# A change to a kernel

A Trainium2 kernel in raw Bass. Each change is traced through the code before it is run; then its result is given, and at the end why.

## The inputs

From the reference program:

~~~python
D_MODEL = 1024
BATCH = 1
SEQ = 256
DEPTH = 1
D_MIX = D_MODEL
N_HEADS_A = 8
HEAD_DIM_A = 64
DIL_CONFIGS = ((128, 1), (512, 4), (2048, 16))
Q_BLOCK = 128
N_HEADS_B = 8
QK_NOPE = 64
QK_ROPE = 32
V_DIM = 64
Q_LORA = 384
KV_LORA = 256
ROPE_BASE = 10000.0
D_FF = 2816
CONV_WIDTH = 3
EPS = 1e-6
NEG = -1e30
WIDTH_A = N_HEADS_A * HEAD_DIM_A
WIDTH_B = N_HEADS_B * V_DIM
IN_SIZES = (WIDTH_A, WIDTH_A, WIDTH_A, Q_LORA, KV_LORA, QK_ROPE)
D_IN = sum(IN_SIZES)
SPLIT_POINTS = tuple(int(v) for v in np.cumsum(IN_SIZES)[:-1])
DEPTH_2 = 4
N_MIXERS = 3
GRID_W = 64
CONV_WIDTH_2 = 31
NAT_HEADS = 16
NAT_HEAD_DIM = D_MODEL // NAT_HEADS
NAT_MAX_KH = 8
NAT_KW = 16
RET_HEADS = 4
RET_KEY_DIM = D_MODEL // RET_HEADS
RET_VAL_DIM = 2 * RET_KEY_DIM
RET_CHUNK = 128
RET_ROPE_BASE = 10000.0
FFN_DIM = ((8 * D_MODEL // 3 + 127) // 128) * 128
FFN_CONV_WIDTH = 3
N_CONV_LAYERS = (DEPTH_2 + 2) // 3
N_NAT_LAYERS = (DEPTH_2 + 1) // 3
N_RET_LAYERS = DEPTH_2 // 3
def setup_inputs(seed=0):
    out = dict(first_inputs(seed))
    for name, value in second_inputs(seed + 1).items():
        if name != "x":
            out[name + "_2"] = value
    return out
def setup_inputs(seed=0):
    import zlib
    import numpy as np
    out = dict(_drawn_inputs(seed))
    spreads = {}
    factors = {'norm1_g_2': 3.119,
     'norm2_g_2': 2.817,
     'conv_b_in_2': 4.588,
     'conv_ln_g_2': 4.291,
     'conv_ln_b_2': 4.737,
     'nat_q_norm_g_2': 8.0,
     'nat_k_norm_g_2': 8.0,
     'nat_rpb_2': 27.493,
     'ret_gn_g_2': 23.667,
     'ffn_dw_b_2': 2.773}
    for name, (base, spread) in spreads.items():
        noise = np.random.default_rng([zlib.crc32(name.encode()), seed]).standard_normal(out[name].shape)
        drawn = base * np.exp(spread * noise) if base else spread * noise
        out[name] = __import__('jax').numpy.asarray(drawn.astype(out[name].dtype))
    for name, factor in factors.items():
        out[name] = (out[name] * factor).astype(out[name].dtype)
    return out
~~~

## The kernel

This version passes the check below. Parts that the changes do not touch are left out, as marked.

~~~python
import math
import numpy as np
import concourse.bass as bass
from concourse import mybir
from collections import Counter
from contextlib import ExitStack
F32 = mybir.dt.float32
F32R = mybir.dt.float32r
ACT = mybir.ActivationFunctionType
ALU = mybir.AluOpType
AX = mybir.AxisListType
P = 128
S = 256
# ... lines 14 to 16 left out
RING = 3
FF = 2816
FT = FF // P
EPS = 1e-6
NEG = -1e30
HA, HDA = 8, 64
HB, NOPE, ROPE = 8, 64, 32
SCALE_B = (NOPE + ROPE) ** -0.5
# ... lines 25 to 30 stand in the diff
PADC = CW // 2
PERIOD = 272
N_FREQ = PERIOD // 2
REST = N_FREQ - P
GROUP = 256
# ... lines 36 to 48 left out
    at, off = {}, 0
# ... lines 50 to 54 left out
        at[name] = off
        off += n
    return at, off
def pre_gain(name, t):
    if name == "mix":
        return "norm_mix_pre", t
    if name == "ffn0":
        return "norm_ffn_pre", t
    if name.startswith("ffn"):
        return "norm2_g_2", DT * (int(name[3:]) - 1) + t
    return "norm1_g_2", DT * ("conv0", "nat", "ret", "conv1").index(name) + t
def const_layout():
    at, off = {}, 0
    for name, n in (("ident", P), ("ones", P), ("half_ones", P), ("rope_cos", S), ("rope_sin", S),
                    ("rot_cos", S), ("rot_sin", S), ("fwd", 2 * S), ("bwd", 2 * S)):
        at[name] = off
# ... lines 71 to 73 left out
    at, n = const_layout()
# ... lines 75 to 99 left out
        for at, part in ((0, re), (REST, im), (32, swapped_im), (32 + REST, swapped_re)):
# ... lines 101 to 119 left out
def dilated_bias():
# ... lines 121 to 125 left out
    log_count = np.where(count > 0, np.log(np.maximum(count, 1)), NEG)
    out = np.empty((P, HA, 2, S), np.float32)
    for h in range(HA):
        slope = 2.0 ** (-8.0 * (h + 1) / HA)
# ... lines 130 to 142 stand in the diff
def build_program(nc, wstream, x_in, params_in, gains_in, consts_in, bias_in, window_in, taps_in, conv_rows_in,
# ... lines 144 to 160 left out
    with ExitStack() as ctx:
        def sb(name, shape, dt=F32):
            return ctx.enter_context(nc.sbuf_tensor(name, shape, dt))
        def sem(name):
            return ctx.enter_context(nc.semaphore(name))
# ... lines 166 to 169 left out
        h_hi = sb("h_hi", [P, 16, S], F32R)
        h_lo = sb("h_lo", [P, 16, S], F32R)
# ... lines 172 to 178 left out
        rs_row = sb("rs_row", [P, S])
# ... lines 180 to 182 left out
        y_v = sb("y_v", [P, 4])
        y_r = sb("y_r", [P, 4])
        y_t = sb("y_t", [P, 4])
        eps_a = sb("eps_a", [P, 2])
        ss = sb("ss", [P, 4])
# ... lines 188 to 199 stand in the diff
        DOWN0 = 3
        ORDER = (0, 2, 1, 3)
        raw_full = [sem(f"raw_full{i}") for i in range(RING)]
        bias_full = [sem(f"bias_full{i}") for i in range(4)]
# ... lines 204 to 212 left out
        root_diag, row_sum, row_done = sem("root_diag"), sem("row_sum"), sem("row_done")
# ... lines 214 to 218 left out
        hn_done, hhi_done, hlo_done = sem("hn_done"), sem("hhi_done"), sem("hlo_done")
        evac_done = sem("evac_done")
        sum_ready = sem("sum_ready")
        lin_done, taps_done, gelu_done = sem("lin_done"), sem("taps_done"), sem("gelu_done")
# ... lines 223 to 228 stand in the diff
        waved = sem("waved")
# ... lines 230 to 246 left out
        def pcol(name, i=0):
            return par[:, PA[name] + i:PA[name] + i + 1]
# ... lines 249 to 254 left out
        def turn_bank(n):
            return bank[DOWN0 + ORDER[n]]
# ... lines 257 to 275 left out
        def value_banks(name, c):
# ... lines 277 to 282 stand in the diff
            at = slice(8 + 2 * (g % 2), 10 + 2 * (g % 2))
            return flat(h_hi[:, at, :]), flat(h_lo[:, at, :])
        half_ones_r = h_hi[:, 12, 0:P]
        def turn_bank_conv(n):
            return bank[(0, 1, 2, 7)[n]]
        def region(off, *dims):
            n = int(np.prod(dims))
            assert off + n <= ARENA, (off, n)
            v = arena[:, off:off + n]
            if len(dims) == 2:
                v = v.rearrange("p (a b) -> p a b", a=dims[0])
            return v
        sc_buf = region(0, 3, 512)
        pt_buf = region(1536, 2, 512)
        y_tok = region(2560, 2, D)
        A0 = 4608
        qk_a = region(A0, 8, S)
        v_a = region(A0 + 2048, 2, HA * VW)
        lat = region(A0 + 3088, 6, S)
        q_b = region(A0 + 4624, HB, S)
        k_b = region(A0 + 6672, HB, S)
        v_b = region(A0 + 8720, 2, HB * VW)
        rope_t = region(A0 + 9760, 2, 512)
# ... lines 306 to 312 stand in the diff
        xs = region(2560, 2, D)
        glu_in = region(0, 2, 512)
        glu_out = region(1024, 2, GROUP)
        wave = region(1536, 2, 512)
        y_conv = region(2560, 2, D)
# ... lines 318 to 336 left out
        def bias_slot(h):
            return bias_a[:, h % 4, :] if h % 4 < 2 else flat(lat[:, 2 * (h % 4) - 4:2 * (h % 4) - 2, :])
        def has_bias(g):
            return g < HA or g >= HA + HB
        def bias_count(g):
            return g + 1 if g < HA else g + 1 - HB
        def y_bank(group, j):
            return bank[4 + 2 * (group % 2) + j]
# ... lines 345 to 381 left out
        def _(pool):
# ... lines 383 to 397 left out
            def ones_columns(v):
                for j in range(2):
# ... lines 400 to 408 stand in the diff
                for at in range(0, HALF if first_half else widths[c], piece):
                    part = slice(at, at + piece)
                    last = nc.gpsimd.tensor_tensor(w_lo[:, c % RING, part], raw[:, c % RING, part],
                                                   w_hi[:, c % RING, part].bitcast(F32), ALU.subtract)
                last.then_inc(first_lows if first_half else lo_done, 1)
            pool.wait_ge(consts_loaded, 32)
            pool.wait_ge(tables_loaded, 32)
            for name in stages:
# ... lines 417 to 422 stand in the diff
                        if h == 2:
                            pool.wait_ge(hlo_done, DT + 5)
                        if h >= 4:
                            pool.wait_ge(biased, bias_count(h - 4))
                        pool.dma_start(bias_slot(h), bias_in[:, h * 512:(h + 1) * 512]).then_inc(bias_full[h % 4], 16)
                    for c in (17, 18, 19):
                        low_parts(c0 + c, 512)
                    pool.wait_ge(hlo_done, 2 * DT + 5)
# ... lines 431 to 436 left out
                if name == "nat":
                    if c0 == 0:
                        bias_table()
                    for n in range(8):
                        g = k["sq"]
                        hi, lo = sq_parts(g)
# ... lines 443 to 448 stand in the diff
                    k["conv"] += 1
                    pool.wait_ge(wave_lo, 9 * k["conv"])
                    low_parts(c0 + 10, 256, first_half=True)
                if name == "ret":
                    for c in range(8):
                        dst = (k_r if c % 2 else q_r)[:, 2 * (c // 2):2 * (c // 2) + 2, :]
# ... lines 455 to 470 left out
        def _(act):
# ... lines 472 to 502 left out
            def split_h(tiles, silu=None):
                for i, t in enumerate(tiles):
                    act.wait_ge(hn_done, k["hn"] + 1)
                    h = hn[:, k["slot"] % 2, :]
                    if silu:
                        nc.scalar.activation(h, h, ACT.Silu, bias=silu(i)).then_inc(silu_done, 1)
                        k["silu"] += 1
                        act.wait_ge(silu_done, k["silu"])
                    nc.scalar.activation(h_hi[:, t, :], h, ACT.Copy).then_inc(hhi_done, 1)
                    k["hn"] += 1
                    k["slot"] += 1
            def evac(c, dst, src, scale=1.0):
# ... lines 515 to 521 stand in the diff
                        act.wait_ge(wide_half, k["wide"])
                    else:
                        act.wait_ge(chunk_used, c + 2)
                    to, values = dst[:, j, :], (banks[j] if banks else bank[(c + j) % 3])[:, :]
                    if heads is not None:
# ... lines 527 to 533 stand in the diff
                k["evac"] += 2
            def tables_of(func):
                nc.scalar.activation(unread[:, k["unread"]:k["unread"] + 1], hn[:, 0, 0:1] if not k["unread"] else cc("ones", P)[:, 0:1],
                                     func, bias=0.0 if k["unread"] else 1.0)
                k["unread"] += 1
            def token_root():
                k["v"] += 1
                act.wait_ge(v_ready, k["v"])
                nc.scalar.activation(tok_y[:, :], tok_v[:, :], ACT.Abs_reciprocal_sqrt).then_inc(ars_done, 1)
            def x_squares(pieces):
                for n in pieces:
                    q = ORDER[n]
                    if k["x"]:
                        act.wait_ge(x_ready, k["x"] - 3 + n)
# ... lines 548 to 554 stand in the diff
                    act.wait_ge(idle_set, 1)
                    tables_of(ACT.Abs_reciprocal_sqrt)
                    act.wait_ge(consts_loaded, 32)
                else:
                    x_squares((0, 1))
                for n in range(4):
# ... lines 561 to 568 stand in the diff
                        nc.scalar.activation(w_hi[:, 0, quarter], raw[:, 0, quarter], ACT.Copy).then_inc(half_hi, 1)
                if c0 == 0:
                    act.wait_ge(raw_full[0], 16)
                    nc.scalar.activation(w_hi[:, 0, HALF:CH], raw[:, 0, HALF:CH], ACT.Copy).then_inc(hi_done, 1)
                    act.wait_ge(raw_full[1], 16)
                    nc.scalar.activation(w_hi[:, 1, 0:HALF], raw[:, 1, 0:HALF], ACT.Copy).then_inc(half_hi, 1)
                    nc.scalar.activation(w_hi[:, 1, HALF:CH], raw[:, 1, HALF:CH], ACT.Copy).then_inc(hi_done, 1)
                    x_squares((0, 1))
                x_squares((2, 3))
                token_root()
                split_hi(c0 + 2)
                if then:
                    then()
                if not by_row:
# ... lines 583 to 589 stand in the diff
                    if n < 3:
                        act.wait_ge(sum_ready, k["whole"] + n + 1)
                    else:
# ... lines 593 to 599 stand in the diff
                    if n < 16:
                        act.wait_ge(max_done, g + 1)
                        if not has_bias(g):
# ... lines 603 to 610 stand in the diff
                        last_values()
                    if n > 0 and n - 1 not in dve_copies:
# ... lines 613 to 619 stand in the diff
                    if n in extra:
                        extra[n]()
                k["heads"] += 16
            def turned_hi(group, gain):
                k["y_turned"] += 1
                act.wait_ge(y_turned, k["y_turned"])
                src = y_bank(group, 1)
# ... lines 627 to 633 stand in the diff
            def y_squares(cols, at, group, last=False):
                if at:
                    act.wait_ge(y_squared, at)
                for j in range(2):
                    act.wait_ge(yev_done, 2 * group + 1 + (j if last else 1))
# ... lines 639 to 673 left out
            for name in stages:
                c0 = first_chunk[name]
                def decay_functions():
                    nc.scalar.activation(dec[:, 0, :], par[:, PA["ret_log2_inv_decay_2"]:PA["ret_log2_inv_decay_2"] + 8],
                                         ACT.Exp, scale=-math.log(2.0)).then_inc(dec_a, 1)
                    act.wait_ge(dec_v, 1)
                    nc.scalar.activation(dec[:, 2, :], dec[:, 1, :], ACT.Ln).then_inc(dec_a, 1)
# ... lines 681 to 687 stand in the diff
                        if c not in (0, 3, 4):
# ... lines 689 to 827 left out
                elif name == "nat":
                    nc.scalar.activation(half_ones_r, cc("half_ones", P), ACT.Copy).then_inc(half_set, 1)
                    for c in range(12):
                        if 0 < c < 11:
                            split_hi(c0 + c + 2)
                        if c < 8:
                            evac(c0 + c, pair(qk_n, c), bank[(c0 + c) % 3][:, :])
                            squares([(pair(qk_n, c), 512, evac_done, k["evac"])])
                            g = k["sq"] - 1
                            act.wait_ge(sq_done, g + 1)
                            nc.scalar.activation(sq_parts(g)[0], sq[:, g % 2, :], ACT.Copy).then_inc(sq_hi_done, 1)
# ... lines 839 to 848 stand in the diff
                elif name == "ret":
# ... lines 850 to 891 left out
        def _(dve):
# ... lines 893 to 973 left out
            def newton_steps():
# ... lines 975 to 980 left out
                dve.wait_ge(newton, k["newton"] + 2)
# ... lines 982 to 994 stand in the diff
                        nc.vector.tensor_tensor(w_lo[:, 0, part], raw[:, 0, part], w_hi[:, 0, part].bitcast(F32), ALU.subtract)\
                                 .then_inc(half_lo if n < 2 else lo_done, 1)
                k["hlo"] += 8
                if c0 == 0:
                    for part, ready, made in ((slice(0, HALF), (half_hi, 3), half_lo), (slice(HALF, CH), (hi_done, 2), lo_done)):
                        dve.wait_ge(*ready)
                        nc.vector.tensor_tensor(w_lo[:, 1, part], raw[:, 1, part], w_hi[:, 1, part].bitcast(F32), ALU.subtract)\
                                 .then_inc(made, 1)
                else:
                    split_lo(c0 + 1, second=True)
                token_root()
                if not by_row:
                    split_lo(c0 + 2)
                    return
                for j in range(2):
                    d = hn[:, 0, j * P:(j + 1) * P]
                    if squared:
                        nc.vector.tensor_scalar(d, cc("ident", P), tok_v[:, j:j + 1], EPS, ALU.mult, ALU.mult).then_inc(root_diag, 1)
                    else:
                        nc.vector.tensor_scalar(d, cc("ident", P), tok_y[:, j:j + 1], None, ALU.mult).then_inc(root_diag, 1)
                split_lo(c0 + 2)
                if then:
                    then()
                k["row"] += 1
                dve.wait_ge(row_done, k["row"])
# ... lines 1020 to 1032 left out
            def post(eps=None):
# ... lines 1034 to 1042 left out
                def add(n):
                    q = ORDER[n]
                    dve.wait_ge(post_step, step0 + n + 1)
                    nc.vector.scalar_tensor_tensor(x_piece(q), xs_piece(q), tok_y[:, q // 2:q // 2 + 1], x_piece(q),
                                                   ALU.mult, ALU.add).then_inc(x_ready, 1)
# ... lines 1048 to 1050 left out
                add(0)
                add(1)
                add(2)
                weighted(3)
# ... lines 1055 to 1085 stand in the diff
                        dve.wait_ge(score_done, g + 1)
                    if g >= 2:
                        dve.wait_ge(exp_done, g - 1)
# ... lines 1089 to 1108 left out
            def y_evac(group):
# ... lines 1110 to 1113 left out
                for j in range(2):
                    y = by_head(y_bank(group, j)[:, 0:4 * VW])[:, :, 0:NHD]
                    dve.wait_ge(z_done, 2 * group + j + 1)
                    nc.vector.tensor_tensor(y_tok[:, j, (group % 4) * S:(group % 4 + 1) * S].rearrange("p (h w) -> p h w", w=NHD), y,
                                            z_inv[:, group % 2, j, :].unsqueeze(2).broadcast_to([P, 4, NHD]), ALU.mult)\
                             .then_inc(yev_done, 1)
            def turned_lo(group, gain):
                src = y_bank(group, 1)
                k["hhi"] += 2
                k["hlo"] += 2
                dve.wait_ge(hhi_done, k["hhi"])
# ... lines 1125 to 1131 stand in the diff
                    ins.then_inc(hlo_done, 1)
            def ffn(index, c0, gain):
# ... lines 1134 to 1141 left out
                def taps(t, a):
                    for n in range(4):
                        w = n % 2
                        src, dst = up_n[:, a, w * S:(w + 1) * S], lin[:, a, w * S:(w + 1) * S]
# ... lines 1146 to 1206 left out
            for name in stages:
                c0 = first_chunk[name]
                def gain(t, name=name):
                    return pcol(*pre_gain(name, t))
                if name == "mix":
# ... lines 1212 to 1266 left out
                    def ratio_of_roots():
# ... lines 1268 to 1279 left out
                        nc.vector.scalar_tensor_tensor(y_r[:, :], y_t[:, :], 1.5, y_r[:, :], ALU.add, ALU.mult).then_inc(newton, 1)
                        dve.wait_ge(newton, k["newton"] + 4)
                        nc.vector.tensor_tensor(y_t[:, 0:2], y_r[:, 0:2], y_v[:, 0:2], ALU.mult).then_inc(newton, 1)
                        dve.wait_ge(newton, k["newton"] + 5)
# ... lines 1284 to 1290 stand in the diff
                    for j in range(2):
                        y = y_tok[:, j, 512:1024]
                        nc.vector.tensor_scalar(y, y, y_t[:, 2 + j:3 + j], None, ALU.mult).then_inc(y_scaled, 1)
                    for n in range(2):
                        k["hhi"] += 2
                        k["hlo"] += 2
                        dve.wait_ge(hhi_done, k["hhi"])
# ... lines 1298 to 1312 left out
                elif name.startswith("conv"):
# ... lines 1314 to 1441 left out
                    for t in range(8):
# ... lines 1443 to 1445 left out
                        nc.vector.tensor_tensor(h_lo[:, t, :], h_conv[:, t, :], h_hi[:, t, :].bitcast(F32), ALU.subtract)\
                                 .then_inc(hlo_done, 1)
                        if t == 1:
                            dve.wait_ge(first_lows, k["conv"])
# ... lines 1450 to 1453 left out
                    for c in range(13, 16):
# ... lines 1455 to 1465 stand in the diff
                            gain = pcol("nat_q_norm_g_2" if c <= 4 else "nat_k_norm_g_2")
# ... lines 1467 to 1475 stand in the diff
                    residual_sums(c0 + 15)
                elif name == "ret":
                    P_, W_, L_, D_, R_, E_, M_, G_ = (dec[:, n, :] for n in range(8))
                    def decay_constants():
                        dve.wait_ge(dec_a, 1)
                        nc.vector.tensor_scalar(W_, P_, -1.0, 1.0, ALU.mult, ALU.add).then_inc(dec_v, 1)
# ... lines 1482 to 1601 left out
        def _(pe):
# ... lines 1603 to 1619 left out
            def root_row():
                k["row"] += 1
                pe.wait_ge(root_diag, 2 * k["row"])
                if k["stat"]:
                    pe.wait_ge(stat_read, k["stat"])
                nc.tensor.matmul(stat[:, 0:S], ones, hn[:, 0, :], start=True, stop=True).then_inc(row_sum, 1)
# ... lines 1626 to 1719 left out
            def score_pair(scores, g):
                g0 = k["heads"]
                for e in (g, g + 1):
                    if e >= 2:
                        pe.wait_ge(*((biased, bias_count(e - 2)) if has_bias(e - 2) else (exp_done, e - 1)))
                for j in range(2):
                    for e in (g, g + 1):
                        q, key = scores(e - g0, j)
                        ins = nc.tensor.matmul(bank[e % 2][:, j * S:(j + 1) * S], q, key, start=True, stop=True)
                        if j:
                            ins.then_inc(score_done, 1)
# ... lines 1731 to 1741 left out
                def transpose(g):
                    pe.wait_ge(exp_done, g + 1)
                    if g >= 2:
                        pe.wait_ge(pt_copied[g % 2], g // 2)
                    for kt in range(2):
                        for j in range(2):
                            last = nc.tensor.transpose(bank[2 + g % 2][:, kt * S + j * P:kt * S + (j + 1) * P],
                                                       sc_buf[:, g % 3, j * S + kt * P:j * S + (kt + 1) * P], ident)
                    last.then_inc(pt_done, 1)
# ... lines 1751 to 1774 left out
            def turn_outputs(group, dst, ready):
                pe.wait_ge(*ready)
                for t in range(2):
                    for j in range(2):
                        at = (2 * group + t) * P
                        last = nc.tensor.transpose(dst[:, t * S + j * P:t * S + (j + 1) * P], y_tok[:, j, at:at + P], ident)
                last.then_inc(y_turned, 1)
# ... lines 1782 to 1812 left out
            for name in stages:
# ... lines 1814 to 1873 left out
                elif name.startswith("conv"):
# ... lines 1875 to 1937 left out
                    for n in range(4):
                        pe.wait_ge(y_normal, 8 * (k["conv"] - 1) + 2 * n + 2)
                        for t in (2 * n, 2 * n + 1):
                            for i in range(2):
                                at = (t % 2) * S + i * P
                                last = nc.tensor.transpose(turn_bank_conv(n)[:, at:at + P], y_norm[:, i, t * P:(t + 1) * P], ident)
# ... lines 1944 to 1946 left out
                elif name == "nat":
                    def split_sum(n):
                        hi, lo = sq_parts(k["sq"])
                        k["sq"] += 1
                        if k["stat"]:
                            pe.wait_ge(stat_read, k["stat"])
                        pe.wait_ge(half_set, 1)
                        pe.wait_ge(sq_lo_done, n + 1)
# ... lines 1955 to 1973 stand in the diff
                            split_sum(c - 1)
                    k["hlo"] += 8
# ... lines 1976 to 1982 stand in the diff
                    k["hlo"] += 8
                elif name == "ret":
                    for c in range(24):
                        free = (rot_v, 2 * (c - 3) + 2) if c < 11 else (evac_done, e0 + c - 10)
                        if c < 8:
                            feature_chunk(c0 + c, wait_h=k["hlo"] if c == 0 else None, free=free if c >= 3 else None,
                                          between=root_row if c == 1 else None)
# ... lines 1990 to 2051 left out
    at = 0
    def put(*blocks):
        nonlocal at
        flat = np.concatenate([b.reshape(P, -1) for b in blocks], 1)
# ... lines 2056 to 2065 left out
        flat = split_columns(w, cols)
# ... lines 2067 to 2134 left out
    at, n = param_layout()
# ... lines 2136 to 2148 left out
    bias = np.concatenate([a["conv_b"], a["ffn_dw_b_2"]]).reshape(5, 1, 2, FT, P)
# ... lines 2150 to 2158 left out
def lay_out(inputs, stages=ALL_STAGES):
    a = {name: np.asarray(v) for name, v in inputs.items()}
    return {
        "wstream": pack_weights(a, stages),
        "x_in": np.ascontiguousarray(a["x"][0].reshape(2, P, D)),
        "params": pack_params(a),
# ... lines 2165 to 2171 stand in the diff
def declare(nc, arrays, stages=ALL_STAGES):
# ... lines 2173 to 2183 left out
~~~

## The check

Each version is built for the chip and then run in the instruction-level simulator with its race detector on. The run must end, and the outputs must be finite and agree with the reference within bounds. A version can fail by a data race, a semaphore race, a deadlock, NaN or inf, wrong values, a read of memory that it has not written, or a refusal by the build. The simulator fills memory that was never written with NaN and refuses most reads of bytes that still belong to an earlier tile.

## Change 1, to the kernel above

~~~diff
--- before.py
+++ after.py
@@ -25,6 +25,8 @@
 QL, KL = 384, 256
 NH, NHD = 16, 64
 GW, KW = 64, 16
+ROWS = S // GW
+WINDOWS = (0, 32, 96, 128)
 VW = NHD + 1
 RH, RKD, RVD = 4, 256, 512
 CW = 31
@@ -130,13 +132,22 @@
         out[:, h] = (-slope * dist + log_count).reshape(2, P, S).transpose(1, 0, 2)
     return out.reshape(P, -1)
 def window_bias(rpb):
-    col = np.arange(GW)
+    token = np.arange(S)
+    col, row = token // ROWS, token % ROWS
     start = np.clip(col - KW // 2, 0, GW - KW)
-    inside = (col[None, :] >= start[:, None]) & (col[None, :] < start[:, None] + KW)
-    at = np.clip(col[None, :] - col[:, None] + KW - 1, 0, 2 * KW - 2)
-    out = np.empty((2, GW, NH, 6, GW), np.float32)
-    for r in range(2):
-        out[r] = np.where(inside[None, None], rpb[:, 5 - r:11 - r][:, :, at], np.float32(NEG)).transpose(2, 0, 1, 3)
+    out = np.empty((P, NH, 2, P), np.float32)
+    for b, first in enumerate(WINDOWS):
+        q, key = np.arange(64 * b, 64 * b + 64)[:, None], np.arange(first, first + P)[None, :]
+        inside = (col[key] >= start[q]) & (col[key] < start[q] + KW)
+        at = np.clip(col[key] - col[q] + KW - 1, 0, 2 * KW - 2)
+        values = np.where(inside[None], rpb[:, row[key] - row[q] + 7, at], np.float32(NEG))
+        out[64 * (b % 2):64 * (b % 2) + 64, :, b // 2] = values.transpose(1, 0, 2)
+    return out.reshape(P, -1)
+def by_column_order():
+    out = np.zeros((P, 2, 2, P), np.float32)
+    to = np.arange(S)
+    of = (to % ROWS) * GW + to // ROWS
+    out[of % P, of // P, to // P, to % P] = 1.0
     return out.reshape(P, -1)
 def load_widths(name):
     return [CH] * len(chunk_widths(name)) if name.startswith("conv") else chunk_widths(name)
@@ -188,12 +199,13 @@
         tok_v = sb("tok_v", [P, 2])
         tok_y = sb("tok_y", [P, 2])
         tok_t = sb("tok_t", [P, 2])
+        tok_n = sb("tok_n", [P, 2])
         y_st = sb("y_st", [P, 2, 4, 6])
         unread = sb("unread", [P, 16])
         y_mv = sb("y_mv", [P, 2, 2])
         r_mv = sb("r_mv", [P, RH, 2, 2])
         r_v, r_y, r_t, r_b = (sb(n, [P, RH, 2]) for n in ("r_v", "r_y", "r_t", "r_b"))
-        ARENA = 16928
+        ARENA = 16960
         arena = sb("arena", [P, ARENA])
         bank = [ctx.enter_context(nc.psum_tensor(f"bank{i}", [P, 512], F32)) for i in range(8)]
         stat = bank[7]
@@ -223,6 +235,7 @@
         prod_done, uhi_done, ulo_done = sem("prod_done"), sem("uhi_done"), sem("ulo_done")
         score_done, biased, exp_done = sem("score_done"), sem("biased"), sem("exp_done")
         max_done, z_done, y_turned, y_scaled = sem("max_done"), sem("z_done"), sem("y_turned"), sem("y_scaled")
+        order_loaded, tok_moved, tok_kept, windows_loaded = (sem(n) for n in ("order_loaded", "tok_moved", "tok_kept", "windows_loaded"))
         pt_copied, y_squared, ones_set = [sem("pt_even"), sem("pt_odd")], sem("y_squared"), sem("ones_set")
         pt_done, pv_done, yev_done = sem("pt_done"), sem("pv_done"), sem("yev_done")
         rope_step, post_step, nq_done = sem("rope_step"), sem("post_step"), sem("nq_done")
@@ -277,6 +290,16 @@
             return (bank[4], bank[5]) if name == "mix" or c == 8 else (bank[6], bank[7])
         def glu_bank(g, t):
             return bank[(2 * g + t) % 3]
+        def by_column(view):
+            return view.rearrange("p (r c) -> p c r", r=ROWS)
+        def columns_of(view):
+            return view.rearrange("p (c r) -> p c r", r=ROWS)
+        def by_row_again(view):
+            return view.rearrange("p (c r) -> p r c", r=ROWS)
+        def rows_of(view):
+            return view.rearrange("p (r c) -> p r c", r=ROWS)
+        def window_values(h, b):
+            return (v_n[:, 0, :], v_w[:, 0, :], v_w[:, 1, :], v_n[:, 1, :])[b][:, h * VW:(h + 1) * VW]
         def flat(view):
             return view.rearrange("p a b -> p (a b)")
         def sq_parts(g):
@@ -306,7 +329,9 @@
         bias_a = region(A0 + 10784, 2, 512)
         qk_n = region(A0, 16, S)
         v_n = region(A0 + 4096, 2, NH * VW)
-        t_n = region(A0 + 6176, NH * 6 * GW)
+        t_n = region(A0 + 6176, NH * S)
+        v_w = region(A0 + 6176 + NH * S, 2, NH * VW)
+        order_n = region(A0 + 6176 + NH * S, 4, P)
         lin = region(0, 2, 512)
         up_n = region(1536, 2, 512)
         u32 = region(1024, 2, S)
@@ -400,9 +425,15 @@
                     nc.gpsimd.memset(by_head(v[:, j, :])[:, :, NHD:VW], 1.0).then_inc(ones_set, 1)
             def bias_table():
                 ones_columns(v_n)
+                pool.dma_start(flat(order_n), window_in[:, NH * S:]).then_inc(order_loaded, 16)
                 for n in range(4):
-                    part = slice(n * NH * 6 * GW // 4, (n + 1) * NH * 6 * GW // 4)
+                    part = slice(n * NH * S // 4, (n + 1) * NH * S // 4)
                     pool.dma_start(t_n[:, part], window_in[:, part]).then_inc(rpb_loaded, 16)
+            def windows(first_head):
+                cols = slice(first_head * VW, (first_head + 8) * VW)
+                for w, cut in enumerate((96, 32)):
+                    pool.dma_start(v_w[0:cut, w, cols], v_n[P - cut:P, 0, cols]).then_inc(windows_loaded, 16)
+                    pool.dma_start(v_w[cut:P, w, cols], v_n[0:P - cut, 1, cols]).then_inc(windows_loaded, 16)
             def low_parts(c, piece, first_half=False):
                 pool.wait_ge(hi_done, c + 1)
                 pool.wait_ge(lo_done, c)
@@ -417,6 +448,7 @@
                 c0 = first_chunk[name]
                 if name == "mix":
                     k["sq"] += 3
+                    k["evac"] += 8
                     ones_columns(v_a)
                     ones_columns(v_b)
                     for h in range(HA):
@@ -443,6 +475,11 @@
                         pool.wait_ge(sq_hi_done, n + 1)
                         nc.gpsimd.tensor_tensor(lo, sq[:, g % 2, :], hi.bitcast(F32), ALU.subtract).then_inc(sq_lo_done, 1)
                         k["sq"] += 1
+                    pool.wait_ge(ones_set, 6)
+                    pool.wait_ge(evac_done, k["evac"] + 10)
+                    windows(0)
+                    pool.wait_ge(evac_done, k["evac"] + 12)
+                    windows(8)
                     for c in (13, 14):
                         low_parts(c0 + c, 512)
                 if name.startswith("conv"):
@@ -515,7 +552,7 @@
                 act.wait_ge(chunk_used, c + 1)
                 nc.scalar.activation(dst, src, ACT.Copy, scale=scale).then_inc(evac_done, 1)
                 k["evac"] += 1
-            def value_evac(c, dst, scaled=True, heads=None, func=ACT.Copy, banks=None):
+            def value_evac(c, dst, scaled=True, heads=None, func=ACT.Copy, banks=None, roots=tok_y):
                 for j in range(2):
                     if j == 0:
                         k["wide"] += 1
@@ -527,7 +564,7 @@
                         to = by_head(to)[:, heads:heads + 8, 0:NHD]
                         values = values.rearrange("p (h w) -> p h w", w=NHD)
                     if scaled:
-                        ins = nc.scalar.activation(to, values, func, scale=tok_y[:, j:j + 1])
+                        ins = nc.scalar.activation(to, values, func, scale=roots[:, j:j + 1])
                     else:
                         ins = nc.scalar.activation(to, values, ACT.Copy)
                     ins.then_inc(evac_done, 1)
@@ -548,7 +585,7 @@
                     else:
                         act.wait_ge(x_loaded, 16)
                     nc.scalar.activation(xs_piece(q), x_piece(q), ACT.Square, accum_out=sum_at(q)).then_inc(piece_sq, 1)
-            def prenorm(c0, gain, by_row=True, then=None):
+            def prenorm(c0, gain, by_row=True, then=None, columns=False):
                 if c0:
                     split_hi(c0 + 1, second=True)
                 if c0 == 0:
@@ -561,8 +598,10 @@
                     k["turned"] += 1
                     act.wait_ge(turned, k["turned"])
                     for t in (2 * n, 2 * n + 1):
-                        nc.scalar.activation(h_hi[:, t, :], turn_bank(n)[:, (t % 2) * S:(t % 2 + 1) * S], ACT.Identity,
-                                             scale=gain(t)).then_inc(hhi_done, 1)
+                        src, dst = turn_bank(n)[:, (t % 2) * S:(t % 2 + 1) * S], h_hi[:, t, :]
+                        if columns:
+                            src, dst = by_column(src), columns_of(dst)
+                        nc.scalar.activation(dst, src, ACT.Identity, scale=gain(t)).then_inc(hhi_done, 1)
                     if c0 == 0 and n < 2:
                         quarter = slice(n * QUARTER, (n + 1) * QUARTER)
                         act.wait_ge(quarter_full[n], 16)
@@ -583,7 +622,10 @@
                     return
                 k["row"] += 1
                 act.wait_ge(row_sum, k["row"])
-                nc.scalar.activation(rs_row[:, :], stat[:, 0:S], ACT.Copy).then_inc(row_done, 1)
+                src, dst = stat[:, 0:S], rs_row[:, :]
+                if columns:
+                    src, dst = by_column(src), columns_of(dst)
+                nc.scalar.activation(dst, src, ACT.Copy).then_inc(row_done, 1)
             def post(c):
                 tables_of(ACT.Abs_reciprocal_sqrt)
                 for n, q in enumerate(ORDER):
@@ -593,7 +635,7 @@
                         act.wait_ge(chunk_used, c + 1)
                     nc.scalar.activation(xs_piece(q), bank[DOWN0 + q][:, :], ACT.Square, accum_out=sum_at(q)).then_inc(piece_sq, 1)
                 token_root()
-            def attention(turned_groups, gain, extra, dve_copies=(), last_values=None):
+            def attention(turned_groups, gain, extra, dve_copies=(), last_values=None, keys=S):
                 g0 = k["heads"]
                 for g in range(g0, g0 + 17):
                     n = g - g0
@@ -603,8 +645,8 @@
                             act.wait_ge(pt_done, g - 2)
                         for j in range(2):
                             i = 2 * (g % 2) + j
-                            view = sc_buf[:, g % 3, j * S:(j + 1) * S]
-                            src = view if has_bias(g) else bank[g % 2][:, j * S:(j + 1) * S]
+                            view = sc_buf[:, g % 3, j * keys:(j + 1) * keys]
+                            src = view if has_bias(g) else bank[g % 2][:, j * keys:(j + 1) * keys]
                             ins = nc.scalar.activation(view, src, ACT.Exp, bias=neg_max[:, i:i + 1])
                         ins.then_inc(exp_done, 1)
                     if n == 1:
@@ -613,7 +655,7 @@
                         act.wait_ge(pt_done, g)
                         if g - 1 >= 2:
                             act.wait_ge(pv_done, g - 2)
-                        nc.scalar.activation(pt_buf[:, (g - 1) % 2, :], bank[2 + (g - 1) % 2][:, :], ACT.Copy)\
+                        nc.scalar.activation(pt_buf[:, (g - 1) % 2, 0:2 * keys], bank[2 + (g - 1) % 2][:, 0:2 * keys], ACT.Copy)\
                                  .then_inc(pt_copied[(g - 1) % 2], 1)
                     if n in (8, 12, 16) and n // 4 - 2 in turned_groups:
                         turned_hi(n // 4 - 2, gain)
@@ -627,7 +669,7 @@
                 for t in range(2):
                     part = src[:, t * S:(t + 1) * S]
                     if gain is None:
-                        ins = nc.scalar.activation(h_hi[:, 2 * group + t, :], part, ACT.Copy)
+                        ins = nc.scalar.activation(rows_of(h_hi[:, 2 * group + t, :]), by_row_again(part), ACT.Copy)
                     else:
                         ins = nc.scalar.activation(h_hi[:, 2 * group + t, :], part, ACT.Identity, scale=gain(2 * group + t))
                     ins.then_inc(hhi_done, 1)
@@ -681,7 +723,7 @@
                 then = decay_functions if name == "ret" else None
                 if name.startswith(("ffn", "conv")):
                     then = lambda: tables_of(ACT.Silu)
-                prenorm(c0, lambda t: pcol(*pre_gain(name, t)), not name.startswith("conv"), then)
+                prenorm(c0, lambda t: pcol(*pre_gain(name, t)), not name.startswith("conv"), then, name == "nat")
                 if name == "mix":
                     act.wait_ge(tables_loaded, 32)
                     for c in range(9):
@@ -839,10 +881,11 @@
                         if 1 <= c <= 8:
                             inv_sqrt(512)
                         if c == 9:
-                            value_evac(c0 + 8, v_n, heads=0, banks=value_banks(name, 8))
+                            act.wait_ge(tok_kept, 1)
+                            value_evac(c0 + 8, v_n, heads=0, banks=value_banks(name, 8), roots=tok_n)
                     attention((0, 1, 2), None, {2: lambda: half_hi_of(c0 + 13, 0), 3: lambda: half_hi_of(c0 + 13, 1),
                                                 5: lambda: half_hi_of(c0 + 14, 0), 6: lambda: half_hi_of(c0 + 14, 1)},
-                              last_values=lambda: value_evac(c0 + 10, v_n, heads=8, banks=value_banks(name, 10)))
+                              last_values=lambda: value_evac(c0 + 10, v_n, heads=8, banks=value_banks(name, 10), roots=tok_n), keys=P)
                     turned_hi(3, None)
                     for c in range(13, 16):
                         split_hi(c0 + c + 2)
@@ -982,13 +1025,15 @@
                 nc.vector.scalar_tensor_tensor(y, t, 1.5, y, ALU.add, ALU.mult).then_inc(newton, 1)
                 k["newton"] += 3
                 dve.wait_ge(newton, k["newton"])
-            def prenorm(gain, c0, squared=False, by_row=True, then=None):
+            def prenorm(gain, c0, squared=False, by_row=True, then=None, columns=False):
                 for n in range(4):
                     k["hhi"] += 2
                     dve.wait_ge(hhi_done, k["hhi"])
                     for t in (2 * n, 2 * n + 1):
-                        nc.vector.scalar_tensor_tensor(h_lo[:, t, :], turn_bank(n)[:, (t % 2) * S:(t % 2 + 1) * S], gain(t),
-                                                       h_hi[:, t, :].bitcast(F32), ALU.mult, ALU.subtract).then_inc(hlo_done, 1)
+                        src, hi, lo = turn_bank(n)[:, (t % 2) * S:(t % 2 + 1) * S], h_hi[:, t, :].bitcast(F32), h_lo[:, t, :]
+                        if columns:
+                            src, hi, lo = by_column(src), columns_of(hi), columns_of(lo)
+                        nc.vector.scalar_tensor_tensor(lo, src, gain(t), hi, ALU.mult, ALU.subtract).then_inc(hlo_done, 1)
                     if c0 == 0 and n != 2:
                         part = (slice(0, QUARTER), slice(QUARTER, HALF), None, slice(HALF, CH))[n]
                         dve.wait_ge(*((half_hi, n + 1) if n < 2 else (hi_done, 1)))
@@ -1055,31 +1100,25 @@
                 add(3)
                 k["post"] += 4
                 k["whole"] += 3
-            def attention(scale_of, bias_of, turned_groups, gain, extra, dve_copies=()):
+            def attention(scale_of, bias_of, turned_groups, gain, extra, dve_copies=(), keys=S):
                 g0 = k["heads"]
                 def add_bias(g, n):
                     dve.wait_ge(score_done, g + 1)
                     if g >= 3:
                         dve.wait_ge(pt_done, g - 2)
-                    s = sc_buf[:, g % 3, :]
+                    s = sc_buf[:, g % 3, 0:2 * keys]
                     bias, wait = bias_of(n)
                     if wait:
                         dve.wait_ge(*wait)
-                    if len(bias) == 1:
-                        nc.vector.scalar_tensor_tensor(s, bank[g % 2][:, :], scale_of, bias[0], ALU.mult, ALU.add)\
-                                 .then_inc(biased, 1)
-                    else:
-                        for j in range(2):
-                            ins = nc.vector.scalar_tensor_tensor(s[:, j * S:(j + 1) * S], bank[g % 2][:, j * S:(j + 1) * S],
-                                                                 scale_of, bias[j], ALU.mult, ALU.add)
-                        ins.then_inc(biased, 1)
+                    nc.vector.scalar_tensor_tensor(s, bank[g % 2][:, 0:2 * keys], scale_of, bias, ALU.mult, ALU.add)\
+                             .then_inc(biased, 1)
                 for g in range(g0, g0 + 16):
                     n = g - g0
                     if has_bias(g) and n % 2 == 0:
                         add_bias(g, n)
                         add_bias(g + 1, n + 1)
                     if has_bias(g):
-                        s = sc_buf[:, g % 3, :]
+                        s = sc_buf[:, g % 3, 0:2 * keys]
                         dve.wait_ge(biased, bias_count(g))
                     else:
                         s = bank[g % 2][:, :]
@@ -1125,7 +1164,7 @@
                 for t in range(2):
                     part, slot = src[:, t * S:(t + 1) * S], 2 * group + t
                     if gain is None:
-                        ins = nc.vector.tensor_tensor(h_lo[:, slot, :], part, h_hi[:, slot, :].bitcast(F32), ALU.subtract)
+                        ins = nc.vector.tensor_tensor(rows_of(h_lo[:, slot, :]), by_row_again(part), rows_of(h_hi[:, slot, :].bitcast(F32)), ALU.subtract)
                     else:
                         ins = nc.vector.scalar_tensor_tensor(h_lo[:, slot, :], part, gain(slot), h_hi[:, slot, :].bitcast(F32),
                                                              ALU.mult, ALU.subtract)
@@ -1284,7 +1323,7 @@
                         nc.vector.tensor_tensor(y_t[:, 2:4], y_t[:, 0:2], y_r[:, 2:4], ALU.mult).then_inc(newton, 1)
                         k["newton"] += 6
                         dve.wait_ge(newton, k["newton"])
-                    attention(HDA ** -0.5, lambda h: ([bias_slot(h)], (bias_full[h % 4], 16 * (h // 4 + 1))),
+                    attention(HDA ** -0.5, lambda h: (bias_slot(h), (bias_full[h % 4], 16 * (h // 4 + 1))),
                               (0, 1), lambda t: pcol("out_norm_a", t), {
                                   15: variance_a}, dve_copies=(9, 11, 13, 15))
                     ratio_of_roots()
@@ -1455,11 +1494,14 @@
                         split_lo(c0 + c)
                     residual_sums(c0 + 13)
                 elif name == "nat":
-                    prenorm(gain, c0, squared=True)
+                    prenorm(gain, c0, squared=True, columns=True)
                     eps_row = rs_row[:, :].unsqueeze(1).broadcast_to([P, 2, S])
                     for c in range(11):
                         if c:
                             split_lo(c0 + c + 2)
+                        if c == 1:
+                            dve.wait_ge(tok_moved, 1)
+                            nc.vector.tensor_copy(tok_n[:, :], bank[3][:, 0:2]).then_inc(tok_kept, 1)
                         if 1 <= c <= 8:
                             root(1, 1.0 / NHD, 512, eps_row)
                             qk = pair(qk_n, c - 1)
@@ -1467,9 +1509,7 @@
                             nc.vector.scalar_tensor_tensor(qk, qk, gain, rs_y[:, :], ALU.mult, ALU.mult).then_inc(nq_done, 1)
                     k["wide"] += 2
                     dve.wait_ge(rpb_loaded, 64)
-                    attention(NHD ** -0.5,
-                              lambda h: ([t_n[:, (6 * h + 2 - 2 * j) * GW:(6 * h + 6 - 2 * j) * GW] for j in range(2)], None),
-                              (0, 1, 2), None, {})
+                    attention(NHD ** -0.5, lambda h: (t_n[:, h * S:(h + 1) * S], None), (0, 1, 2), None, {}, keys=P)
                     turned_lo(3, None)
                     for c in range(13, 16):
                         split_lo(c0 + c + 2)
@@ -1955,19 +1995,73 @@
                         nc.tensor.matmul(stat[:, 0:2 * S], half_ones_r, hi, start=True, stop=False)
                         nc.tensor.matmul(stat[:, 0:2 * S], half_ones_r, lo, start=False, stop=True).then_inc(sum_done, 1)
                         k["stat"] += 1
-                    def nat_scores(h, j):
-                        r = slice(64 * (h % 2), 64 * (h % 2) + 64)
-                        return qk_n[r, h // 2, j * P:(j + 1) * P], qk_n[r, 8 + h // 2, :]
+                    def root_columns():
+                        root_row()
+                        pe.wait_ge(order_loaded, 16)
+                        for j in range(2):
+                            for i in range(2):
+                                last = nc.tensor.matmul(bank[3][:, j:j + 1], order_n[:, 2 * i + j, :], tok_y[:, i:i + 1],
+                                                        start=i == 0, stop=i == 1)
+                        last.then_inc(tok_moved, 1)
+                    def nat_scores(g):
+                        g0 = k["heads"]
+                        for e in (g, g + 1):
+                            if e >= 2:
+                                pe.wait_ge(*((biased, bias_count(e - 2)) if has_bias(e - 2) else (exp_done, e - 1)))
+                        for i in range(2):
+                            for b in (2 * i, 2 * i + 1):
+                                for e in (g, g + 1):
+                                    h, rows_ = e - g0, slice(64 * (b % 2), 64 * (b % 2) + 64)
+                                    r = slice(64 * (h % 2), 64 * (h % 2) + 64)
+                                    ins = nc.tensor.matmul(bank[e % 2][rows_, i * P:(i + 1) * P], qk_n[r, h // 2, 64 * b:64 * b + 64],
+                                                           qk_n[r, 8 + h // 2, WINDOWS[b]:WINDOWS[b] + P], start=True, stop=True)
+                                    if b == 3:
+                                        ins.then_inc(score_done, 1)
+                    def nat_transpose(g):
+                        pe.wait_ge(exp_done, g + 1)
+                        if g >= 2:
+                            pe.wait_ge(pt_copied[g % 2], g // 2)
+                        for i in range(2):
+                            last = nc.tensor.transpose(bank[2 + g % 2][:, i * P:(i + 1) * P], sc_buf[:, g % 3, i * P:(i + 1) * P], ident)
+                        last.then_inc(pt_done, 1)
+                    def nat_value(g):
+                        g0 = k["heads"]
+                        h = g - g0
+                        if g == g0:
+                            pe.wait_ge(evac_done, k["evac"])
+                        if h % 8 == 0:
+                            pe.wait_ge(windows_loaded, 64 + 8 * h)
+                        pe.wait_ge(pt_copied[g % 2], g // 2 + 1)
+                        if h % 4 == 0 and h >= 8:
+                            pe.wait_ge(hlo_done, k["hlo"] + h // 2 - 2)
+                        for b in range(4):
+                            rows_ = slice(64 * (b % 2), 64 * (b % 2) + 64)
+                            last = nc.tensor.matmul(y_bank(g // 4, b // 2)[rows_, (h % 4) * VW:(h % 4 + 1) * VW],
+                                                    pt_buf[:, g % 2, 64 * b:64 * b + 64], window_values(h, b), start=True, stop=True)
+                        last.then_inc(pv_done, 1)
+                    def window_attention():
+                        g0 = k["heads"]
+                        for g in range(g0, g0 + 16):
+                            if g % 2 == 0 and g + 2 < g0 + 16:
+                                nat_scores(g + 2)
+                            nat_transpose(g)
+                            group = (g - g0) // 4 - 1
+                            if g % 4 == 3 and group >= 0:
+                                turn_outputs(group, y_bank(group, 1), (yev_done, 2 * (g0 // 4 + group) + 2))
+                            if g > g0:
+                                nat_value(g - 1)
+                        nat_value(g0 + 15)
+                        k["heads"] += 16
                     for c in range(12):
                         free = (evac_done, e0 + c - 2) if c >= 3 else None
                         if c < 8:
                             feature_chunk(c0 + c, wait_h=k["hlo"] if c == 0 else None, free=free,
-                                          between={1: root_row, 2: lambda: split_sum(0)}.get(c))
+                                          between={1: root_columns, 2: lambda: split_sum(0)}.get(c))
                         else:
                             if c == 10:
                                 pe.wait_ge(evac_done, e0 + 8)
                                 pe.wait_ge(nq_done, 5)
-                                score_pair(nat_scores, k["heads"])
+                                nat_scores(k["heads"])
                                 pe.wait_ge(stat_read, k["stat"])
                             token_chunk(c0 + c, c % 2, banks=value_banks(name, c - c % 2))
                         if 2 <= c <= 8:
@@ -1976,7 +2070,7 @@
                     k["evac"] += 12
                     pe.wait_ge(nq_done, 8)
                     pe.wait_ge(ones_set, 6)
-                    attention(nat_scores, lambda h, kt: v_n[:, kt, h * VW:(h + 1) * VW], (0, 1, 2))
+                    window_attention()
                     out_chunks(c0 + 12, 4, 0, k["hlo"],
                                [(pt_copied[1], 16), (yev_done, 14), (hlo_done, k["hlo"] + 6), (yev_done, 16)],
                                {0: lambda: turn_outputs(3, y_bank(3, 1), (yev_done, 16))})
@@ -2165,7 +2259,7 @@
         "gains": np.concatenate([a["norm_mix_post"], a["norm_ffn_post"]]),
         "consts": build_constants(),
         "dilated_bias": dilated_bias(),
-        "window_bias": window_bias(a["nat_rpb_2"][0]),
+        "window_bias": np.concatenate([window_bias(a["nat_rpb_2"][0]), by_column_order()], 1),
         "tap_table": dft_tables()[2],
         "conv_rows": conv_rows(a),
     }
~~~

### Trace

1. Hunks in order.
- Constants: `ROWS`=4, `WINDOWS`=(0,32,96,128).
- `window_bias` becomes [P, 16·2·128]; `by_column_order` is a new 512-column permutation.
- `tok_n` [P,2]; `ARENA` 16960; four new semaphores.
- View helpers and `window_values`; regions `t_n`, `v_w`, `order_n`.
- Pool: `order_n` DMA, `windows`, mix `k["evac"] += 8`, and two evac waits in nat.
- ACT: `roots` in `value_evac`, `columns` in prenorm and row copy, `keys` in attention, reordered `turned_hi`, `tok_kept` wait.
- DVE: the same reorderings, copy to `tok_n`, single bias operand.
- PE: `root_columns`, `nat_scores`, `nat_transpose`, `nat_value`, `window_attention`.
- Input packing appends the permutation to `window_bias`.

2. Do the regions fit? A0=4608. `t_n` runs from 10784 to 14880, `v_w` adds 2·16·65=2080 and ends at 16960, equal to `ARENA`. `order_n` covers 14880 to 15392, inside `v_w`. SBUF growth is 32+2 floats per partition, which is small.

3. Do the four windows cover the attention? Column order puts 4 rows per column, so block b holds columns 16b to 16b+15. b=0 needs columns 0..22 and has 0..31. b=1 needs 8..38 and has 8..39. b=2 needs 24..54 and has 24..55. b=3 needs 40..63 and has 32..63. The old row index was (5-r)+(2-2j)+key row = 7-(2j+r)+key row, which is the new `row[key] - row[q] + 7`. Bias values agree.

4. Are the bytes of `v_w` right? `windows` with cut 96 copies `v_n[32:128, 0]` and `v_n[0:32, 1]`, keys 32..159. Cut 32 copies `v_n[96:128, 0]` and `v_n[0:96, 1]`, keys 96..223. Partition ranges sit in dim 0. They match `window_values` for b=1 and b=2.

5. Is the reordering consistent? ACT reads `by_column(src)` and writes `columns_of(dst)`, both [P,64,4]; DVE does likewise for `h_lo`, and `rs_row` is filled the same way, so the epsilon row matches q and k. On the way out, `by_row_again(part)` goes to `rows_of(h_hi...)`, returning to row order for the residual. In `order_n[:, 2*i+j, :]` the contraction index is the old token in tile i and the output index is the new token in tile j, so bank 3 columns 0 and 1 receive the permuted `tok_y`.

6. Is bank 3 free for `root_columns`? It was `turn_bank(0)`. Chunk 0 waits for `k["hlo"]`, so its DVE reads are done, and feature chunks use banks 0..2. `tok_y` is final because `root_diag` follows DVE `token_root()`. Column 1's `start` clears bits and leaves column 0's data, whose group is closed. DVE copies after `tok_moved`, and ACT waits on `tok_kept` before values, so the later transpose into bank 3, behind `exp_done`, is ordered after it.

7. Could the window DMAs overwrite `order_n` before PE reads it? Provided the count base is right, `pool.wait_ge(evac_done, k["evac"] + 10)` needs the first value evacuations, which follow `act.wait_ge(tok_kept, 1)`, hence `tok_moved`. The base of 8 for mix depends on lines left out, so it is not judged.

8. Scores, with g0=16. For e=16 the operands are partitions 0..63 and bank 0; for e=17 partitions 64..127 and bank 1. The Trainium skill's PSUM page says different row tiles must not write one bank together; here they use different banks. Output blocks of 64 rows begin at 0 or 64, legal column tiles, and a 64-row `start` clears only its two quadrants. `score_done` rises at b=3, the last matmul of each head. The first pair needs tiles 0 and 8, covered by `nq_done` 5.

9. Transposes and values. Two 128-wide transposes give column 64b+q, as `pt_buf[:, g % 2, 64 * b:64 * b + 64]` expects. The output goes to `y_bank(g // 4, b // 2)` at row 64(b%2), token 64b+q, as `y_tok` expects. Reuse at h=8 waits for hlo+2 and at h=12 for hlo+4, two `turned_lo` increments per group. The max reduction is left out.

10. Do the counts of `windows_loaded` name particular DMAs? `windows(0)` issues four DMAs, 64 in all, for head columns 0..519. `windows(8)` issues four more to 128 for columns 520..1039. PE waits `64 + 8 * h`: 64 at h=0 and 128 at h=8. The second wait is the full total and is sound. The first is a partial total if the second group can be in flight.

11. Can it be? Between the groups Pool waits only `pool.wait_ge(evac_done, k["evac"] + 12)`; nothing waits for `windows_loaded` 64. Evacuations 11 and 12 come from ACT's `last_values`, fed by PE chunks 10 and 11. Neither the printed `value_evac` waits nor `max_done` depends on a window DMA. PE itself does `pe.wait_ge(evac_done, k["evac"])` after `k["evac"] += 12`, so it reaches its wait for 64 only once Pool may already have issued `windows(8)`.

12. Does sharing the Pool queue order them? The Trainium skill's DMA page says each of 16 engines posts its own +1, that nothing orders DMAs across engines, and that two in-flight DMAs sharing a semaphore can satisfy an intermediate count before the earlier one lands. Thus, for example, 60 increments from the first group and 4 from the second meet `>= 64` while part of `v_w` for heads 0..7 is still unwritten. The same kernel gives `bias_full` four semaphores and `quarter_full` one each, while `rpb_loaded` is waited on only at its total of 64. No printed line closes this.

13. Is there a hang? Pool's `low_parts(c0 + 13)` now comes after evac 12, which ACT produces without needing those lows. The shown waits form no cycle.

14. Weighing. Mapping, banks and space hold in the printed lines. The fault found is the wait for 64 on `windows_loaded`, which increments of either DMA group can meet. It exists in the ordering of every schedule, even if timing happens to land the first group early. The resulting unordered read of `v_w` is its consequence. The forecast is a semaphore race reported at that wait; the remaining doubt is whether the detector treats one Pool queue as ordered.

Verdict before the run: it fails with a semaphore race (chance of passing: 27 in 100).

### Result

The version failed with a semaphore race.

~~~text
SemaphoreRace: PE (I-7994) waits for semaphore $157 windows_loaded >= 64, which can be met by Pool (I-224) (incremented it to 16), Pool (I-225) (incremented it to 32), Pool (I-226) (incremented it to 48), Pool (I-227) (incremented it to 64) and also by Pool (I-225) (incremented it to 32), Pool (I-226) (incremented it to 48), Pool (I-227) (incremented it to 64), Pool (I-229) (incremented it to 80): on hardware the wait may pass after either.
~~~

## Trying a fix

Steps 10 to 12 found it: the message's PE wait for `windows_loaded` >= 64 is also met with Pool I-229, first DMA of `windows(8)`, in place of I-224. A repair can order that second group after the first four completions; a Pool wait between the groups does so.

~~~diff
--- before.py
+++ after.py
@@ -479,4 +479,5 @@
                     pool.wait_ge(evac_done, k["evac"] + 10)
                     windows(0)
+                    pool.wait_ge(windows_loaded, 64)
                     pool.wait_ge(evac_done, k["evac"] + 12)
                     windows(8)
~~~

With Pool held at 64, none of the four DMAs of `windows(8)` is issued before all four of `windows(0)` have landed, so 64 has one meaning for PE, and 128 is the total. The new wait depends only on DMAs already issued, so it adds no cycle. The remaining doubt is a second fault behind the first: the evacuation base of 8 or the max reduction, both resting on left-out lines. Chance of passing: 85 in 100.

The patched version passed the check.

The run confirms that the message is gone and that no second fault stood behind it in the check; the patched version was not run on a chip. The patch cures the fault: `pool.wait_ge(windows_loaded, 64)` makes 64 mean the first group alone. It gives up the overlap of the two groups' copies. A semaphore for each group at `windows` and in `nat_value` would keep that overlap.

## Why change 1 failed

The deciding rule comes from the message and from the Trainium skill's page on DMA: with two DMAs in flight on one semaphore, an intermediate count does not show that the earlier data has landed. Before the change PE read `v_n` directly, and no copy stood between. A chip could be harmed too: `nat_value` could read `v_w` bytes not yet landed. That was not run.

The trace in hindsight. The forecast before the first run was right, and steps 10 to 12 decided it. The result settles step 14's doubt: the checker does not take DMAs on the Pool queue as completing in order.

Recounted, the regions end at 16960 and the four windows cover their blocks. Step 7 left the base of 8 for `mix` open because of unprinted lines, and step 9 left out the max reduction. The patched version keeps both unchanged and passes the check. The hang asked about in step 13 is likewise absent there.

To carry over. When a change adds DMAs in groups on one semaphore, compare each wait with the sum of all increments that may be in flight by then. A wait for the first group's share is sound if every increment of the later group is ordered after that wait, or after all the increments that the wait counts. Otherwise add such an order, or give each group its own semaphore.
